# Expert-phase start rearranged: row splitting shared between the scalar engine and GpSimd, half-chunk weight prefetch, fewer whole-row gathers, and hand-offs around the routing

A Trainium2 kernel in raw Bass, reviewed for correctness before it was run.

## The reference

~~~python
import jax, jax.numpy as jnp
from jax import lax
import numpy as np
D_MODEL = 1024
BATCH = 1
SEQ = 512
DEPTH = 1
MEM_LEN = 256
ATT_HEADS = 16
ATT_KV_HEADS = 4
ATT_HEAD_DIM = 64
WINDOW = 128
HG_HEADS = 8
HG_DK = 128
HG_DV = D_MODEL // HG_HEADS
HG_CHUNK = 64
X_HEADS = 4
X_HEAD_DIM = D_MODEL // X_HEADS
N_GROUPS = 4
EXPERTS_PER_GROUP = 8
N_EXPERTS = N_GROUPS * EXPERTS_PER_GROUP
TOP_K = 2
EXPERT_FF = 512
EPS = 1e-6
NEG_BIG = -1e30
F_FLOOR = 1e-30
ATT_Q = ATT_HEADS * ATT_HEAD_DIM
ATT_KV = ATT_KV_HEADS * ATT_HEAD_DIM
HG_K = HG_HEADS * HG_DK
HG_V = HG_HEADS * HG_DV
IN_WIDTHS = (ATT_Q, ATT_KV, ATT_KV, HG_K, HG_K, HG_V, HG_V, D_MODEL, D_MODEL)
P_IN = ATT_Q + 2 * ATT_KV + 2 * HG_K + 2 * HG_V + 2 * D_MODEL
kernel_name = "hybrid_swa_sink_hgrn2_gated_merge_hier_moe"
def rms_norm(x, g):
    xf = x.astype(jnp.float32)
    y = xf * lax.rsqrt(jnp.mean(xf * xf, axis=-1, keepdims=True) + EPS)
    return (y * g.astype(jnp.float32)).astype(x.dtype)
def sliding_window_attention(q, k, v, sinks):
    B, S = q.shape[0], q.shape[1]
    nb = S // WINDOW
    G = ATT_HEADS // ATT_KV_HEADS
    f32 = jnp.float32
    qb = q.reshape(B, nb, WINDOW, ATT_KV_HEADS, G, ATT_HEAD_DIM).astype(f32)
    kb = k.reshape(B, nb, WINDOW, ATT_KV_HEADS, ATT_HEAD_DIM).astype(f32)
    vb = v.reshape(B, nb, WINDOW, ATT_KV_HEADS, ATT_HEAD_DIM).astype(f32)
    def with_prev(t):
        prev = jnp.pad(t[:, :-1], ((0, 0), (1, 0), (0, 0), (0, 0), (0, 0)))
        return jnp.concatenate([prev, t], axis=2)
    kk, vv = with_prev(kb), with_prev(vb)
    s = jnp.einsum('bnqhgd,bnshd->bnhgqs', qb, kk) * (ATT_HEAD_DIM ** -0.5)
    qi = jnp.arange(WINDOW)[:, None]
    kj = jnp.arange(2 * WINDOW)[None, :]
    dist = qi + WINDOW - kj
    blk = jnp.arange(nb)[:, None, None]
    valid = (dist >= 0) & (dist < WINDOW) & ((blk > 0) | (kj >= WINDOW))
    s = jnp.where(valid[None, :, None, None], s, NEG_BIG)
    sink = sinks.astype(f32).reshape(ATT_KV_HEADS, G)[None, None, :, :, None, None]
    m = jnp.maximum(jnp.max(s, axis=-1, keepdims=True), sink)
    p = jnp.where(valid[None, :, None, None], jnp.exp(s - m), 0.0)
    denom = jnp.sum(p, axis=-1, keepdims=True) + jnp.exp(sink - m)
    o = jnp.einsum('bnhgqs,bnshd->bnqhgd', p / denom, vv)
    return o.reshape(B, S, ATT_Q)
def hgrn2_chunkwise(q, k, logf, v):
    B, S = q.shape[0], q.shape[1]
    nc = S // HG_CHUNK
    def to_chunks(t):
        return t.reshape(B, nc, HG_CHUNK, HG_HEADS, t.shape[-1]).transpose(1, 0, 3, 2, 4)
    causal = jnp.tril(jnp.ones((HG_CHUNK, HG_CHUNK), dtype=bool))
    def step(state, xs):
        qc, kc, gc, vc = xs
        b = jnp.cumsum(gc, axis=2)
        o_inter = jnp.einsum('bhtk,bhkv->bhtv', qc * jnp.exp(b), state)
        diff = b[:, :, :, None, :] - b[:, :, None, :, :]
        decay = jnp.where(causal[:, :, None], jnp.exp(jnp.minimum(diff, 0.0)), 0.0)
        a = jnp.einsum('bhtk,bhtsk,bhsk->bhts', qc, decay, kc)
        o_intra = jnp.einsum('bhts,bhsv->bhtv', a, vc)
        b_last = b[:, :, -1:, :]
        new_state = (jnp.exp(b_last[:, :, 0, :])[..., None] * state
                     + jnp.einsum('bhsk,bhsv->bhkv', kc * jnp.exp(jnp.minimum(b_last - b, 0.0)), vc))
        return new_state, o_inter + o_intra
    s0 = jnp.zeros((B, HG_HEADS, HG_DK, HG_DV), jnp.float32)
    _, o = lax.scan(step, s0, (to_chunks(q), to_chunks(k), to_chunks(logf), to_chunks(v)))
    return o.transpose(1, 0, 3, 2, 4).reshape(B, S, HG_HEADS, HG_DV)
def cross_attention(h, memn, w_q, w_kv, w_o):
    B, S = h.shape[0], h.shape[1]
    q = (h @ w_q).reshape(B, S, X_HEADS, X_HEAD_DIM)
    k, v = jnp.split(memn @ w_kv, 2, axis=-1)
    k = k.reshape(B, -1, X_HEADS, X_HEAD_DIM)
    v = v.reshape(B, -1, X_HEADS, X_HEAD_DIM)
    s = jnp.einsum('bqhd,bmhd->bhqm', q, k).astype(jnp.float32) * (X_HEAD_DIM ** -0.5)
    p = jax.nn.softmax(s, axis=-1)
    o = jnp.einsum('bhqm,bmhd->bqhd', p, v.astype(jnp.float32)).reshape(B, S, D_MODEL)
    return o.astype(h.dtype) @ w_o
def hierarchical_moe(h, w_router, b_router, w_gate_up, w_down):
    B, S, D = h.shape
    t = h.reshape(B * S, D)
    logits = (t @ w_router + b_router).astype(jnp.float32)
    g_prob = jax.nn.softmax(logits[:, :N_GROUPS], axis=-1)
    e_logits = logits[:, N_GROUPS:].reshape(-1, N_GROUPS, EXPERTS_PER_GROUP)
    g_top, g_idx = lax.top_k(g_prob, 1)
    e_in = jnp.take_along_axis(e_logits, g_idx[:, :, None], axis=1)[:, 0]
    e_top, e_idx = lax.top_k(e_in, TOP_K)
    e_w = jax.nn.softmax(e_top, axis=-1) * g_top
    eid = g_idx * EXPERTS_PER_GROUP + e_idx
    combine = jnp.sum(jax.nn.one_hot(eid, N_EXPERTS, dtype=jnp.float32) * e_w[..., None], axis=1)
    out = jnp.zeros((B * S, D), jnp.float32)
    for e in range(N_EXPERTS):
        gate, up = jnp.split(t @ w_gate_up[e], 2, axis=-1)
        y = (jax.nn.silu(gate) * up) @ w_down[e]
        out = out + combine[:, e:e + 1] * y.astype(jnp.float32)
    return out.astype(h.dtype).reshape(B, S, D)
def setup_inputs(seed: int = 0) -> dict:
    key = jax.random.key(seed)
    ks = jax.random.split(key, 20)
    n = jax.random.normal
    D = D_MODEL
    return {
        "x": n(ks[0], (BATCH, SEQ, D), jnp.float32),
        "mem": n(ks[1], (BATCH, MEM_LEN, D), jnp.float32),
        "mix_norm": 1.0 + 0.05 * n(ks[2], (DEPTH, D), jnp.float32),
        "w_in": n(ks[3], (DEPTH, D, P_IN), jnp.float32) * D ** -0.5,
        "b_in": 0.02 * n(ks[4], (DEPTH, P_IN), jnp.float32),
        "attn_sinks": 0.5 * n(ks[5], (DEPTH, ATT_HEADS), jnp.float32),
        "hg_lb_logits": 0.5 * n(ks[6], (DEPTH, HG_K), jnp.float32),
        "hg_out_norm": 1.0 + 0.05 * n(ks[7], (DEPTH, HG_DV), jnp.float32),
        "w_out": n(ks[8], (DEPTH, D, D), jnp.float32) * D ** -0.5,
        "cross_norm": 1.0 + 0.05 * n(ks[9], (DEPTH, D), jnp.float32),
        "mem_norm": 1.0 + 0.05 * n(ks[10], (D,), jnp.float32),
        "w_cq": n(ks[11], (DEPTH, D, D), jnp.float32) * D ** -0.5,
        "w_ckv": n(ks[12], (DEPTH, D, 2 * D), jnp.float32) * D ** -0.5,
        "w_co": n(ks[13], (DEPTH, D, D), jnp.float32) * D ** -0.5,
        "ffn_norm": 1.0 + 0.05 * n(ks[14], (DEPTH, D), jnp.float32),
        "w_router": n(ks[15], (DEPTH, D, N_GROUPS + N_EXPERTS), jnp.float32) * D ** -0.5,
        "b_router": 0.01 * n(ks[16], (DEPTH, N_GROUPS + N_EXPERTS), jnp.float32),
        "w_gate_up": n(ks[17], (DEPTH, N_EXPERTS, D, 2 * EXPERT_FF), jnp.float32) * D ** -0.5,
        "w_down": n(ks[18], (DEPTH, N_EXPERTS, EXPERT_FF, D), jnp.float32) * EXPERT_FF ** -0.5,
        "final_norm": 1.0 + 0.05 * n(ks[19], (D,), jnp.float32),
    }
def reference(x, mem, mix_norm, w_in, b_in, attn_sinks, hg_lb_logits, hg_out_norm, w_out,
              cross_norm, mem_norm, w_cq, w_ckv, w_co, ffn_norm, w_router, b_router,
              w_gate_up, w_down, final_norm):
    B, S = x.shape[0], x.shape[1]
    f32 = jnp.float32
    offs = [sum(IN_WIDTHS[:i + 1]) for i in range(len(IN_WIDTHS) - 1)]
    lb_soft = jax.nn.softmax(hg_lb_logits.astype(f32), axis=0)
    lb_all = jnp.cumsum(lb_soft, axis=0) - lb_soft[0]
    memn = rms_norm(mem, mem_norm)
    for l in range(DEPTH):
        h = rms_norm(x, mix_norm[l])
        proj = h @ w_in[l] + b_in[l]
        q_a, k_a, v_a, q_h, f_h, i_h, og_h, g_a, g_h = jnp.split(proj, offs, axis=-1)
        att = sliding_window_attention(
            q_a.reshape(B, S, ATT_HEADS, ATT_HEAD_DIM),
            k_a.reshape(B, S, ATT_KV_HEADS, ATT_HEAD_DIM),
            v_a.reshape(B, S, ATT_KV_HEADS, ATT_HEAD_DIM),
            attn_sinks[l])
        lb = lb_all[l].reshape(HG_HEADS, HG_DK)
        fpre = f_h.astype(f32).reshape(B, S, HG_HEADS, HG_DK)
        f_gate = lb + (1.0 - lb) * jax.nn.sigmoid(fpre)
        logf = jnp.log(jnp.maximum(f_gate, F_FLOOR))
        k_h = (1.0 - lb) * jax.nn.sigmoid(-fpre)
        qh = jax.nn.silu(q_h.astype(f32)).reshape(B, S, HG_HEADS, HG_DK)
        vh = i_h.astype(f32).reshape(B, S, HG_HEADS, HG_DV)
        o_h = hgrn2_chunkwise(qh, k_h, logf, vh)
        hg = rms_norm(o_h, hg_out_norm[l]).reshape(B, S, HG_V) * jax.nn.silu(og_h.astype(f32))
        mix = (jax.nn.sigmoid(g_a.astype(f32)) * att + jax.nn.sigmoid(g_h.astype(f32)) * hg).astype(x.dtype)
        x = x + mix @ w_out[l]
        x = x + cross_attention(rms_norm(x, cross_norm[l]), memn, w_cq[l], w_ckv[l], w_co[l])
        x = x + hierarchical_moe(rms_norm(x, ffn_norm[l]), w_router[l], b_router[l], w_gate_up[l], w_down[l])
    return rms_norm(x, final_norm)
_drawn_inputs = setup_inputs
def setup_inputs(seed=0):
    import zlib
    import numpy as np
    out = dict(_drawn_inputs(seed))
    spreads = {}
    factors = {'attn_sinks': 8.0,
     'cross_norm': 3.005,
     'mem_norm': 2.872,
     'ffn_norm': 2.717,
     'b_router': 6.891}
    for name, (base, spread) in spreads.items():
        noise = np.random.default_rng([zlib.crc32(name.encode()), seed]).standard_normal(out[name].shape)
        drawn = base * np.exp(spread * noise) if base else spread * noise
        out[name] = __import__('jax').numpy.asarray(drawn.astype(out[name].dtype))
    for name, factor in factors.items():
        out[name] = (out[name] * factor).astype(out[name].dtype)
    return out
~~~

## The kernel before

This version passed the check below.

Parts that the change does not touch are left out, as marked.

~~~python
import numpy as np
import concourse.bass as bass
from concourse import mybir
from concourse.alu_op_type import AluOpType as ALU
from contextlib import ExitStack
F32 = mybir.dt.float32
BF16 = mybir.dt.bfloat16
I32 = mybir.dt.int32
U32 = mybir.dt.uint32
ACT = mybir.ActivationFunctionType
AX = mybir.AxisListType
P = 128
SEQ, D, MEM = 512, 1024, 256
NT, MT, KC = SEQ // P, MEM // P, D // P
HEADS, KVH, HD = 16, 4, 64
NJ = 8
XH, XD = 4, 256
NG, EPG, NE, FF = 4, 8, 32, 512
EPS, NEG, FLOOR, BIG = 1e-6, -1e30, 1e-30, 1e38
LN_CUT = 2.0 ** -60
ATT_SCALE, X_SCALE = HD ** -0.5, XD ** -0.5
C_QA, C_KA, C_VA, C_QH, C_FH, C_IH, C_OG, C_GA, C_GH = 0, 1024, 1280, 1536, 2560, 3584, 4608, 5632, 6656
LN_EXP_SET = "natural_log_exp_and_others"
SLOTS = 64
NB = 7
WB = 3
LEVELS = 7
FAR_ROW = 2.0 ** 20
LATE = 2
EARLY, REST = 6, 512
SPLITS = NT * D // REST
PAIRS_OF = ((0, 1), (4, 6), (3, 5))
PAIR_AT = (0, 7, 15)
ITEMS = 22
VALUE_AT = 14
HALF_K, HALF_T = KC // 2, SEQ // 2
class Steps:
    def __init__(self, eng, sem, turn=0, per=0):
        self.eng, self.sem, self.base, self.per, self.n = eng, sem, turn * per, per, 0
# ... lines 40 to 58 left out
def build_kernel(nc, x, mem, mix_norm, w_in, b_in, attn_sinks, hg_lb_logits, hg_out_norm, w_out, cross_norm,
                 mem_norm, w_cq, w_ckv, w_co, ffn_norm, w_router, b_router, w_gate_up, w_down, final_norm, out):
    with ExitStack() as whole:
        def sb(name, shape, dt=F32, ctx=whole):
            return ctx.enter_context(nc.sbuf_tensor(name, shape, dt))
        psum = [whole.enter_context(nc.psum_tensor(f"bank{i}", [P, 512], F32)) for i in range(8)]
# ... lines 65 to 89 left out
        weights_landed = {n: [whole.enter_context(nc.semaphore(f"{n}_landed{i}")) for i in range(WB)]
                          for n in ("gate_up_lo", "gate_up_hi", "down")}
        ring_landed = [whole.enter_context(nc.semaphore(f"ring_landed{q}")) for q in range(4)]
        mem_home, k_home = (nc.dram_tensor(n, (P, KC, MEM), F32, kind="Internal").ap() for n in ("mem_home", "k_home"))
        x_home = nc.dram_tensor("x_home", (P, NT, D), F32, kind="Internal").ap()
        x_away = whole.enter_context(nc.semaphore("x_away"))
        y_dram = nc.dram_tensor("expert_out", ((NE - LATE) * SLOTS, D), F32, kind="Internal").ap()
        x_kept = nc.dram_tensor("x_kept", (P, KC, SEQ), F32, kind="Internal").ap()
# ... lines 98 to 110 left out
        win_landed = [front_scope.enter_context(nc.semaphore(f"win_landed{i}")) for i in range(NB)]
# ... lines 112 to 121 left out
def newton(dve, st, r, a, mean, eps):
# ... lines 123 to 125 left out
    st.link(dve.tensor_tensor(r, r, a, ALU.mult))
def columns(w, n, first=0):
    return w[0].rearrange("(k p) f -> p k f", p=P)[:, :, first + n * P:first + (n + 1) * P]
def token_quarters(h):
    return [[h[:, a * HALF_K:(a + 1) * HALF_K, b * HALF_T:(b + 1) * HALF_T] for b in range(2)] for a in range(2)]
def setup_phase(nc, psum, v):
    g = v
    with ExitStack() as ctx:
        def sb(name, shape, dt=F32):
            return ctx.enter_context(nc.sbuf_tensor(name, shape, dt))
        def sem(name):
            return ctx.enter_context(nc.semaphore(name))
# ... lines 138 to 172 left out
        BLOCKS = KC + 4
        MEM_BANKS = (4, 5, 2, 3)
        @block.sync
        def _(sp):
# ... lines 177 to 182 left out
            weights(0)
            sp.dma_start(x_rows[:], g["x"][0].rearrange("(n p) d -> p n d", p=P)).then_inc(x_landed, 16)
            for n in range(1, BLOCKS):
                weights(n)
# ... lines 187 to 198 left out
        def _(act):
# ... lines 200 to 222 left out
            for k in range(KC):
                act.wait_ge(tr_x, k + 1)
                act.activation(x_t[:, k], psum[4 + k % 2][:], ACT.Copy).then_inc(x_got, 1)
        @block.gpsimd
        def _(pool):
# ... lines 228 to 324 left out
        def _(dve):
# ... lines 326 to 328 left out
            st.link(dve.tensor_tensor(lb_e[:], lb_in[:], lb_in[:], ALU.subtract))
            def root(tiles, cols, first):
                dve.wait_ge(rooted, 2 if first == 0 else 4)
                newton(dve, st, r[:, cols], a[:, cols], ss[:, cols], g["eps"][:, 0:1])
                for t in range(tiles):
# ... lines 334 to 386 left out
def mixer_phase(nc, psum, g):
    ident, eps = g["ident"], g["eps"]
    with ExitStack() as ctx:
        def sb(name, shape, dt=F32, c=ctx):
            return c.enter_context(nc.sbuf_tensor(name, shape, dt))
        mix = g["mix"]
        with ExitStack() as inner:
            def t2(name, shape=(P, SEQ)):
                return [sb(f"{name}{i}", list(shape), c=inner) for i in range(2)]
            def sem(name):
                return inner.enter_context(nc.semaphore(name))
# ... lines 398 to 452 left out
            PROJ, MIX, BANKS_READ, Q_READ = 9, 22, 21, 15
# ... lines 454 to 459 left out
            t_1, t_2, t_3, t_4 = (g["h_sums"][:, i] for i in range(4))
            def both(par, pos):
                return ((e0, qh[par][:]), (gg[par][:], gh), (qa[par][:], ga[par][:]))[pos]
            block = inner.enter_context(nc.Block())
# ... lines 464 to 472 left out
            def _(sp):
                win = g["w_in"][0].rearrange("(k p) f -> p k f", p=P)
                FREED = {0: 7, 1: None, 4: 14, 6: None, 2: 15, 5: 22, 3: None}
# ... lines 476 to 579 left out
            def _(pe):
# ... lines 581 to 648 left out
                def level(l, m, mp):
# ... lines 650 to 665 left out
                    mm.then_inc(lev, 1)
                def transposes(first, last):
                    for i in range(first, last):
                        u, n, half = tiles[i]
# ... lines 670 to 745 left out
            def _(act):
                act.preload_act_table_set(LN_EXP_SET)
                def head_now(t, par, kv):
                    act.activation(now[par][:], g["pack"][:, t, :], ACT.Copy).then_inc(cur, 1)
                    act.activation(kcur[par][:], g["k_dup"][:, kv, :], ACT.Copy).then_inc(k_cur, 1)
                def later(t):
                    return not (isinstance(t, int) and t == 0)
                def read(t, par, pos, i):
# ... lines 754 to 774 left out
                    if c is None:
                        act.activation(dst, bank, ACT.Copy).then_inc(taken, 1)
                    else:
                        if (pos, i) == (0, 3):
# ... lines 779 to 789 left out
                def turn(t, par, m, kv, kvn):
# ... lines 791 to 841 left out
                    act.activation(vh[par][:].rearrange("p c f -> p (c f)"), psum[VALUE_AT % 2][:],
                                   ACT.Copy).then_inc(taken, 1)
                    head(probs_out, 2, 3)
                    act.activation(vcur[par][:], g["v_kv"][:, :, bass.ds(kv * HD, HD)], ACT.Copy).then_inc(v_cur, 1)
                    if not (isinstance(t, int) and t == NJ - 1):
                        head_now(t + 1, 1 - par, kvn)
# ... lines 848 to 868 left out
                def sink_exp(m, mp):
                    act.wait_ge(mxs, m + 1)
                    act.activation(den[:], den[:], ACT.Exp).then_inc(sinke, 1)
                def row_exps(m, mp, first, last):
                    for u, n in units[first:last]:
                        w = slice(P if n == 0 else 0, 2 * P)
                        act.activation(sc[:, u, n, w], sc[:, u, n, w], ACT.Exp, bias=negm[:, u, n:n + 1],
                                       accum_out=rs[:, u, n:n + 1]).then_inc(pex, 1)
                def scaled(m, mp, u):
                    if u == 0:
                        act.wait_ge(den_set, m + 1)
                    for n in range(NT):
                        w = slice(P if n == 0 else 0, 2 * P)
                        act.activation(sc[:, u, n, w], sc[:, u, n, w], ACT.Copy, scale=den[:, u, n:n + 1]).then_inc(pn, 1)
                def state_rows(m, mp):
                    act.wait_ge(ke_tr, m + 1)
                    act.activation(ke_t[:].rearrange("p c k -> p (c k)"), MX1[:], ACT.Copy).then_inc(ke_ev, 1)
                def probs_out(m, mp, *which):
                    for at in which:
                        act.wait_ge(ptr, 4 * m + at + 1)
                        w = 4 if at < 3 else 2
                        act.activation(pt[:, 4 * at:4 * at + w].rearrange("p c t -> p (c t)"),
                                       (SA, SB_)[at % 2][:, 0:w * P], ACT.Copy).then_inc(pev, 1)
                def levels_out(m, mp):
                    act.wait_ge(lev, 7 * m + 2)
                    act.wait_ge(ke_r, 2 * m + 1)
                    first = AL0[:, 0:256].rearrange("p (c t) -> p c t", t=64)
                    second = AL0[:, 256:384].rearrange("p (c t) -> p c t", t=32)
                    act.activation(aa[0:64, :, 64:128], first[0:64], ACT.Copy).then_inc(acc, 1)
                    act.activation(aa[0:32, :, 32:64], second[0:32], ACT.Copy)
                    act.activation(aa[64:96, :, 96:128], second[64:96], ACT.Copy).then_inc(acc, 1)
                def normed(m, mp):
                    act.wait_ge(ost, m + 1)
# ... lines 902 to 1094 left out
def cross_phase(nc, psum, g):
    ident, eps, mix = g["ident"], g["eps"], g["mix"]
    R = g["routing"]
    NR = NG + NE
    with ExitStack() as ctx:
        def sb(name, shape, dt=F32):
            return ctx.enter_context(nc.sbuf_tensor(name, shape, dt))
        def sem(name):
            return ctx.enter_context(nc.semaphore(name))
# ... lines 1104 to 1124 left out
        PAIRS = KC // 2
        DENSE_ITEMS = 2 + 7 * (PAIRS - 1)
        TURNED = [0, 1] + [k for p in range(1, PAIRS) for k in (2 * p + 1, 2 * p)]
# ... lines 1128 to 1136 left out
            sem(n) for n in ("x_scaled", "x_squared", "squares_summed", "mean_mm", "rooted_c"))
        w_r_landed, x_back, gf_landed, w_r_set = sem("w_r_landed"), sem("x_back"), sem("gf_landed"), sem("w_r_scaled")
        scores, maxed, exped, normed, turned, rows, outs, taken = (
            sem(n) for n in ("x_scores", "x_max", "x_exp", "x_probs", "x_turned", "x_rows_s", "x_out", "x_taken"))
        x_steps = sem("x_steps")
        t_summed, w_summed = sem("token_sums"), sem("weight_sums")
        logits_mm, rt, r_exp, counts, back, back_got, back_got_v = (
            sem(n) for n in ("logits", "route_steps", "route_exp", "places", "turned_back", "x_rows_taken", "h_rows_taken"))
        sq_rows, root_s, scaled = sem("rows_squared"), sem("root_s"), sem("h_rows_scaled")
        chosen = sem("chosen")
        consts = sem("route_consts")
        lg = ln[:, NT * NE:NT * NE + NT * NR].rearrange("p (t f) -> p t f", f=NR)
        gp, geq = sb("gp", [P, NT, NG]), sb("geq", [P, NT, NG])
        g1, m1, m2, t1 = (sb(n, [P, NT]) for n in ("g1", "m1", "m2", "t1"))
        e_in, eq, oh1, oh2 = (sb(n, [P, NT, EPG]) for n in ("e_in", "eq", "oh1", "oh2"))
        prod = r[:, 2 * P:3 * P].rearrange("p (t g e) -> p t g e", g=NG, e=EPG)
        sel1, sel2 = R["sel1"][:], R["sel2"][:]
        both = ln[:, 0:NT * NE].rearrange("p (t e) -> p t e", e=NE)
        rev = sb("rev", [P, EPG])
        ROUTE_EXP = (3, 21)
        LOGITS = (psum[2], psum[3], psum[6], psum[7])
        block = ctx.enter_context(nc.Block())
        @block.sync
        def _(sp):
            def weights(pair):
                sp.wait_ge(mm_done, items_of(pair - 2))
                for n in (2 * pair, 2 * pair + 1):
                    src = columns((g["w_out"], g["w_cq"], g["w_co"])[n // KC], n % KC)
                    sp.dma_start(ring[:, n % 4], src).then_inc(landed[n % 4], 16)
# ... lines 1166 to 1171 left out
            for pair in range(8, 10):
                weights(pair)
            load_chunk(sp, g, 0, 0, "gate_up_hi")
            sp.wait_ge(scores, XH)
            load_chunk(sp, g, 1, 1, "gate_up_hi")
            for pair in range(10, 12):
                weights(pair)
            load_chunk(sp, g, 2, 2, "gate_up_lo")
            sp.wait_ge(mm_done, items_of(3 * PAIRS - 1))
            load_chunk(sp, g, 1, 1, "gate_up_lo")
            load_chunk(sp, g, 0, 0, "down")
            load_chunk(sp, g, 2, 2, "gate_up_hi")
            load_chunk(sp, g, 2, 2, "down")
            sp.wait_ge(back_got, KC)
            sp.dma_start(g["x_home"], x_rows[:]).then_inc(g["x_away"], 16)
        @block.gpsimd
        def _(pool):
            pool.iota(rev[:], [[-1, EPG]], base=EPG, channel_multiplier=0,
                      allow_small_or_imprecise_dtypes=True).then_inc(consts, 1)
            def sums_of(pair):
                a, b = ring[:, 2 * pair % 4], ring[:, (2 * pair + 1) % 4]
                n = split_no(pair)
                s_1, s_2, s_4 = w_sums[pair % 2]
                low, high = slice(0, HALF_K), slice(HALF_K, KC)
                if pair >= 2:
                    pool.wait_ge(mm_done, items_of(pair - 2))
# ... lines 1198 to 1222 left out
        def _(pe):
            def block_in(n):
                pe.wait_ge(landed[n % 4], 16 * (3 + n // 4 + 1))
            def bank_of(item):
                if item >= 2:
                    pe.wait_ge(evac, item - 1)
                return psum[item % 2]
            def whole_ks(block, act, ks, first, last, order=range(KC), ready=None):
                item = first_item(block // 2) + block % 2
                for i in ks:
# ... lines 1233 to 1241 left out
            def product(pair, act, i):
# ... lines 1243 to 1263 left out
                mm.then_inc(mm_done, 1)
            def products(pair, act, first, last):
                for i in range(first, last):
                    product(pair, act, i)
# ... lines 1268 to 1297 left out
            def route_rows(i):
# ... lines 1299 to 1305 left out
                if i >= 2:
                    pe.wait_ge(back_got, i - 1)
                for t in range(NT):
                    mm = pe.transpose(psum[4 + i % 2][:, t * P:(t + 1) * P], x_t[:, n, t * P:(t + 1) * P], ident[:])
# ... lines 1310 to 1357 left out
            pe.wait_ge(taken, 8)
            whole_ks(first, o_x, late, 0, KC - 1).then_inc(mm_done, 1)
            whole_ks(second, o_x, late, 0, KC - 1).then_inc(mm_done, 1)
            for pair in range(out + 1, out + PAIRS):
# ... lines 1362 to 1364 left out
                products(pair, o_x, 2, 5)
                route_rows(done + 1)
                products(pair, o_x, 5, 7)
            route_rows(KC - 2)
            route_rows(KC - 1)
            def keep_warm(n):
                for _ in range(n):
                    pe.matmul(psum[1][:], ident[:], x_t[:, 0], start=True, stop=True)
            keep_warm(9)
            pe.wait_ge(chosen, 1)
            pe.matmul(psum[0][:, 0:NE], g["tri"][:], both[:, 0], start=True, stop=True)
            pe.matmul(psum[0][:, NE:NT * NE], g["tri"][:], both[:, 1:NT], start=True, stop=False)
            for u in range(NT - 1, 0, -1):
                mm = pe.matmul(psum[0][:, u * NE:NT * NE], g["ones"][:], both[:, 0:NT - u], start=False, stop=(u == 1))
            mm.then_inc(counts, 1)
            for u in range(NT):
                mm = pe.matmul(psum[2][:, 0:NE], g["ones"][:], both[:, u], start=(u == 0), stop=(u == NT - 1))
            mm.then_inc(counts, 1)
        @block.scalar
        def _(act):
# ... lines 1385 to 1388 left out
            for i, k in enumerate(TURNED):
                act.wait_ge(evac, k + 1 if k < 2 else first_item(k // 2) + (6 if k % 2 else 7))
                act.activation(hg[:, k], x_t[:, k], ACT.Copy, scale=g["g_cross"][:, k:k + 1]).then_inc(hg_set, 1)
                act.activation(sq[:, k], x_t[:, k], ACT.Square).then_inc(squared, 1)
            act.wait_ge(mean_mm, 1)
# ... lines 1394 to 1397 left out
            for h in range(XH):
# ... lines 1399 to 1405 left out
                def rows_of(h):
                    for m in range(MT):
                        act.wait_ge(turned, MT * h + m + 1)
                        if h >= 2:
                            act.wait_ge(outs, 2 * (h - 1))
                        act.activation(pt[h % 2][:, m], psum[4 + m][:], ACT.Copy).then_inc(rows, 1)
                rows_of(h)
            squared_here = 0
            for i, n in enumerate(TURNED):
                act.wait_ge(back, i + 1)
                here = x_rows[:, :, n * P:(n + 1) * P]
                act.activation(here, psum[4 + i % 2][:].rearrange("p (t f) -> p t f", f=P), ACT.Copy).then_inc(back_got, 1)
                act.wait_ge(back_got, i + 1)
                for t in range(NT if i < KC - 2 else 2):
                    if squared_here:
# ... lines 1421 to 1427 left out
            act.activation(r_s[:], ln_s[:], ACT.Exp, scale=-0.5).then_inc(root_s, 1)
            act.wait_ge(rt, 1)
            act.wait_ge(back_got_v, KC)
            for t in range(NT):
                act.activation(h_rows[:, t], h_rows[:, t], ACT.Copy, scale=r_s[:, t:t + 1]).then_inc(scaled, 1)
            act.wait_ge(rt, ROUTE_EXP[0])
            act.activation(gp[:], gp[:], ACT.Exp).then_inc(r_exp, 1)
            act.wait_ge(rt, ROUTE_EXP[1])
            act.activation(t1[:], t1[:], ACT.Exp).then_inc(r_exp, 1)
        @block.vector
        def _(dve):
            def whole_out(block, k, dst, add):
# ... lines 1440 to 1443 left out
                else:
                    dve.tensor_copy(dst[:, k], psum[item % 2][:]).then_inc(evac, 1)
            def products_out(pair, dst, add, first=0, last=7):
                k = 2 * pair % KC
                low, high = slice(0, HALF_T), slice(HALF_T, SEQ)
# ... lines 1449 to 1544 left out
            def rows_scaled(i):
                n = TURNED[i]
                dve.wait_ge(back_got, i + 1)
                c = slice(n * P, (n + 1) * P)
                dve.tensor_tensor(h_rows[:, :, c], x_rows[:, :, c],
# ... lines 1550 to 1560 left out
            for i in range(KC - 2, KC):
                n = TURNED[i]
                dve.wait_ge(back_got, i + 1)
                for t in range(2, NT):
                    here = x_rows[:, t, n * P:(n + 1) * P]
# ... lines 1566 to 1598 left out
            k.link(dve.tensor_reduce(m2[:], eq[:], AX.X, ALU.max))
            first_max(oh2[:], eq[:], m2, EPG)
            k.link(dve.tensor_tensor(t1[:], m2[:], m1[:], ALU.subtract))
            assert k.n == ROUTE_EXP[1], k.n
            k.did(dve.tensor_tensor(sel1.rearrange("p t (g e) -> p t g e", e=EPG), grp,
                                    oh1[:].unsqueeze(2).broadcast_to([P, NT, NG, EPG]), ALU.mult))
            k.did(dve.tensor_tensor(sel2.rearrange("p t (g e) -> p t g e", e=EPG), grp,
                                    oh2[:].unsqueeze(2).broadcast_to([P, NT, NG, EPG]), ALU.mult))
            k.sync()
            dve.tensor_tensor(both, sel1, sel2, ALU.add).then_inc(chosen, 1)
            dve.wait_ge(r_exp, 2)
            k.link(dve.tensor_reduce(g1[:], gp[:], AX.X, ALU.add))
            k.link(dve.reciprocal(g1[:], g1[:]))
            k.link(dve.tensor_scalar(m1[:], t1[:], 1.0, None, ALU.add))
            k.link(dve.reciprocal(m1[:], m1[:]))
            k.did(dve.tensor_tensor(R["weight_1"][:], m1[:], g1[:], ALU.mult))
            k.link(dve.tensor_tensor(t1[:], t1[:], m1[:], ALU.mult))
            k.link(dve.tensor_tensor(R["weight_2"][:], t1[:], g1[:], ALU.mult))
            dve.wait_ge(counts, 1)
# ... lines 1618 to 1625 left out
CHUNKS = {"gate_up_lo": ("w_gate_up", 0, 0), "gate_up_hi": ("w_gate_up", 1, 1), "down": ("w_down", None, 2)}
def load_chunk(eng, g, e, w, name):
    source, half, at = CHUNKS[name]
    dst = g["weights"][w][at][:]
# ... lines 1630 to 1635 left out
    eng.dma_start(dst, src).then_inc(g["weights_landed"][name][w], 16)
def load_gate_up(eng, g, e, w):
    load_chunk(eng, g, e, w, "gate_up_lo")
    load_chunk(eng, g, e, w, "gate_up_hi")
def load_down(eng, g, e, w):
    load_chunk(eng, g, e, w, "down")
def expert_phase(nc, psum, g):
    ident, h_rows = g["ident"], g["h_rows"]
    R = g["routing"]
    y_dram = g["y_dram"]
    y_over = nc.dram_tensor("over_out", (NE * (SEQ - SLOTS), D), F32, kind="Internal").ap()
    FC = FF // P
    with ExitStack() as ctx:
        def sb(name, shape, dt=F32, c=ctx):
            return c.enter_context(nc.sbuf_tensor(name, shape, dt))
        def sem(name, c=ctx):
            return c.enter_context(nc.semaphore(name))
# ... lines 1653 to 1698 left out
        def turn_rows(pe, bank):
# ... lines 1700 to 1702 left out
            return mm
        def gate_up(pe, q, w, bank, ks):
            for k in ks:
                k_half, c = divmod(k, KC // 2)
# ... lines 1707 to 1729 left out
                              yy_q[n * SLOTS:(n + 1) * SLOTS, :]).then_inc(stored, 16)
        with ExitStack() as inner:
            def s2(name):
                return [sem(f"{name}{i}") for i in range(2)]
            gu_lo, gu_hi, dn = (g["weights_landed"][n] for n in ("gate_up_lo", "gate_up_hi", "down"))
            picked, gathered, xr_got, turned, gath_got, gu_mm, ex, used, hid, dn_mm, y_got = (
                sem(n) for n in ("picked", "rows_gathered", "gathered_taken", "rows_turned", "rows_taken",
                                        "gate_up_mm", "gate_exp", "gate_steps", "hidden", "down_mm", "y_got"))
            hid_turned, hid_got = sem("hidden_turned"), sem("hidden_taken")
            table_steps, e_base_set, maxrow, maxrow_got = (
                sem(n) for n in ("table_steps", "e_base_set", "places_max_late_choice", "longest_turned_late_turned"))
            split, x_again = sem("rows_split"), sem("x_again")
            stored = s2("y_stored")
            longest_set = sem("longest_set")
            over_stored = sem("over_stored")
            late_got = sem("late_rows_taken")
            G, R_, U, Y, T = psum[0], psum[1], (psum[2], psum[3]), (psum[4], psum[5]), (psum[6], psum[7])
            PAIRS = NE // 2
            def after(eng, s, n):
                if not isinstance(n, int) or n > 0:
                    eng.wait_ge(s, n)
            FIRST, EACH, LOOPS = 8, 6, 3
            def over_experts(eng, turn):
                for e in range(FIRST):
                    turn(e, e % 2, e % WB, e // 2, e // WB)
                with eng.Fori(0, LOOPS) as i:
                    for n in range(EACH):
                        e = FIRST + n
                        turn(EACH * i + e, e % 2, e % WB, EACH // 2 * i + e // 2, EACH // WB * i + e // WB)
                for e in range(FIRST + EACH * LOOPS, NE):
                    turn(e, e % 2, e % WB, e // 2, e // WB)
            def sync_main(sp):
                def turn(e, q, w, i, j):
                    if not (isinstance(e, int) and e >= NE - WB):
                        sp.wait_ge(gu_mm, e + 1)
                        load_gate_up(sp, g, e + WB, w)
                    if not (isinstance(e, int) and (e < 1 or e - 1 >= NE - WB)):
                        sp.wait_ge(dn_mm, e)
                        load_down(sp, g, e - 1 + WB, (w - 1) % WB)
                over_experts(sp, turn)
                sp.wait_ge(gathered, EARLY)
                sp.wait_ge(split, 4 * SPLITS)
                sp.dma_start(h_rows[:], g["x_home"]).then_inc(x_again, 16)
                last["final_gain"](sp)
            def tensor_main(pe):
                def gather_of(e, q):
                    pe.wait_ge(picked, e + 1)
                    after(pe, xr_got, e)
                    if isinstance(e, int) and e == EARLY:
                        pe.wait_ge(split, 4 * SPLITS)
                    gather(pe, q, R_, whole_rows(e)).then_inc(gathered, 1)
                def rows_of(e):
                    pe.wait_ge(xr_got, e + 1)
                    turn_rows(pe, G).then_inc(turned, 1)
                gather_of(0, 0)
                rows_of(0)
                gather_of(1, 1)
                def hidden_of(e, q):
                    pe.wait_ge(hid, e + 1)
                    after(pe, hid_got, e - 1)
                    turn_hidden(pe, q, T[q]).then_inc(hid_turned, 1)
                def down_of(e, q, w, j):
                    pe.wait_ge(hid_got, e + 1)
                    pe.wait_ge(dn[w], 16 * j + 16)
                    after(pe, y_got, e - 1)
                    down(pe, q, w, Y[q], swapped=isinstance(e, int) and e == NE - 1).then_inc(dn_mm, 1)
# ... lines 1796 to 1803 left out
                            at = j if n == 0 else 1 - j
                            mm = pe.matmul(R_[at * SLOTS:(at + 1) * SLOTS, t * P:(t + 1) * P], late_sel[:, t, j], ident[:],
                                           start=True, stop=True)
                    mm.then_inc(maxrow_got, 1)
                def turn(e, q, w, i, j):
                    pe.wait_ge(gath_got, e + 1)
                    after(pe, hid, e - 1)
                    first = isinstance(e, int) and e == 0
                    pe.wait_ge(gu_lo[w], 16 * j + 16)
                    gate_up(pe, q, w, U[q], range(0, 4))
                    if not first:
                        hidden_of(e - 1, 1 - q)
                    pe.wait_ge(gu_hi[w], 16 * j + 16)
                    gate_up(pe, q, w, U[q], range(4, KC)).then_inc(gu_mm, 1)
                    if not (isinstance(e, int) and e >= NE - 1):
                        rows_of(e + 1)
                    if not (isinstance(e, int) and e >= NE - 2):
                        gather_of(e + 2, q)
                    else:
                        late_table(e - (NE - 2))
                    if not first:
                        down_of(e - 1, 1 - q, (w - 1) % WB, j if w else j - 1)
                    if isinstance(e, int) and e == 2:
# ... lines 1827 to 1833 left out
            def scalar_main(act):
                act.preload_act_table_set(LN_EXP_SET)
                def take(e, q):
                    act.wait_ge(turned, e + 1)
                    after(act, gu_mm, e - 1)
                    act.activation(xg[q][:].rearrange("p c h s -> p (c h s)"), G[:], ACT.Copy).then_inc(gath_got, 1)
                def gathered_rows(e):
                    act.wait_ge(gathered, e + 1)
                    after(act, turned, e)
                    act.activation(xr[:], R_[:], ACT.Copy).then_inc(xr_got, 1)
                def rows_out(e, q, i):
                    act.wait_ge(dn_mm, e + 1)
                    if isinstance(e, int) and e >= NE - LATE:
                        act.wait_ge(stored[1], 16 * (PAIRS - 1))
                        for n in range(2):
                            rows = slice((q ^ n) * SLOTS, (q ^ n) * SLOTS + SLOTS)
                            act.activation(late_yy[n][rows, :], Y[q][rows, :], ACT.Copy).then_inc(y_got if n else late_got, 1)
                        return
                    after(act, stored[q], 16 * i)
                    act.activation(yy[q][:], Y[q][:], ACT.Copy).then_inc(y_got, 1)
                def hidden_rows(e, q):
                    act.wait_ge(hid_turned, e + 1)
# ... lines 1856 to 1868 left out
                        late_rows_of(1)
                    if not (isinstance(e, int) and e == 0):
                        rows_out(e - 1, 1 - q, i + q - 1)
                    if isinstance(e, int) and e == NE - 2:
                        late_rows_of(0)
                def late_rows_of(n):
                    act.wait_ge(maxrow_got, n + 2)
                    act.wait_ge(dn_mm, NE - 2)
                    act.activation(late_turned[n].rearrange("p t s -> p (t s)"), R_[:], ACT.Copy).then_inc(late_got, 1)
                gathered_rows(0)
                take(0, 0)
                gathered_rows(1)
                over_experts(act, turn)
                for q in range(2):
                    act.wait_ge(stored[q], 16 * (PAIRS - 1))
                longest = over["longest"](act)
                hidden_rows(NE - 1, 1)
                rows_out(NE - 1, 1, PAIRS - 1)
                return longest
            TABLE = 37
# ... lines 1889 to 1920 left out
            def gpsimd_main(pool):
# ... lines 1922 to 1929 left out
                              allow_small_or_imprecise_dtypes=True).then_inc(e_base_set, 1)
                    pool.iota(row_of[rows, :], [[2 * SLOTS, NE]], base=half, channel_multiplier=2,
                              allow_small_or_imprecise_dtypes=True).then_inc(e_base_set, 1)
                pool.wait_ge(e_base_set, 5)
                pool.wait_ge(g["x_away"], 16)
                for n in range(SPLITS):
                    t, c = divmod(n, D // REST)
                    c = slice(c * REST, (c + 1) * REST)
                    rest = left[:]
                    pool.tensor_copy(pieces[0][:, t, c], h_rows[:, t, c]).then_inc(split, 1)
                    pool.wait_ge(split, 4 * n + 1)
                    pool.tensor_tensor(rest, h_rows[:, t, c], pieces[0][:, t, c], ALU.subtract).then_inc(split, 1)
                    pool.wait_ge(split, 4 * n + 2)
                    pool.tensor_copy(pieces[1][:, t, c], rest).then_inc(split, 1)
                    pool.wait_ge(split, 4 * n + 3)
                    pool.tensor_tensor(pieces[2][:, t, c], rest, pieces[1][:, t, c], ALU.subtract).then_inc(split, 1)
                pool.wait_ge(split, 4 * SPLITS)
                half_rows = y_dram.rearrange("r (h c) -> (r h) c", h=2)[:, :]
                pool.wait_ge(table_steps, TABLE)
                for e in range(NE - LATE):
                    pool.wait_ge(y_got, e + 1)
                    pool.indirect_dma_start(out=half_rows, out_offset=bass.IndirectOffsetOnAxis(ap=row_at[:, e:e + 1], axis=0),
                                            in_=yy[e % 2][:], in_offset=None, bounds_check=2 * (NE - LATE) * SLOTS - 1,
                                            oob_is_err=False).then_inc(stored[e % 2], 16)
            def vector_main(dve):
                def choose(e, q):
# ... lines 1956 to 1971 left out
                    dve.tensor_tensor(hh[q][:], hh[q][:], up, ALU.mult).then_inc(hid, 1)
                    if isinstance(e, int) and e == NE - 4:
                        late_choice()
                def longest_place():
                    dve.wait_ge(maxrow_got, 1)
                    k = Steps(dve, table_steps, 1, TABLE)
                    k.link(dve.tensor_reduce(at1[0:1, 0:1], T[1][0:1, 0:P], AX.X, ALU.max))
                    dve.tensor_copy(R["longest"][:], at1[0:1, 0:1]).then_inc(longest_set, 1)
                def late_choice():
                    dve.wait_ge(split, 4 * SPLITS)
                    for t in range(NT):
                        for j in range(LATE):
                            e = NE - LATE + j
                            last_one = dve.tensor_scalar(late_sel[:, t, j], g["slot_row"][:], R["at_slot"][:, t, e:e + 1],
                                                         late_weight[:, t, j:j + 1], ALU.is_equal, ALU.mult)
                    last_one.then_inc(maxrow, 1)
                choose(0, 0)
                choose(1, 1)
                row_table(dve)
# ... lines 1991 to 2020 left out
def overflow_pass(nc, psum, g, v, ctx):
    R = g["routing"]
# ... lines 2023 to 2028 left out
    FC = FF // P
    PASSES = SEQ // SLOTS - 1
# ... lines 2031 to 2033 left out
    used = ctx.enter_context(nc.semaphore("over_steps"))
    LOADS = len(range(0, NE, WB))
    G, R_, U, Y, T = psum[0], psum[1], psum[2], psum[4], psum[6]
# ... lines 2037 to 2053 left out
    def tensor_over(pe, longest):
        def turn(p, e, n):
# ... lines 2056 to 2059 left out
            pe.wait_ge(got, n + NE + 1)
            pe.wait_ge(landed["gate_up_lo"], 16 * (n + LOADS) + 16)
            pe.wait_ge(landed["gate_up_hi"], 16 * (n + LOADS) + 16)
            gate_up(pe, 0, 0, U, range(KC)).then_inc(gu_mm, 1)
            pe.wait_ge(hid, n + NE + 1)
            turn_hidden(pe, 0, T).then_inc(hid_turned, 1)
# ... lines 2066 to 2069 left out
    def scalar_over(act, longest):
        act.sem_inc(stored, 32)
        def turn(p, e, n):
            act.wait_ge(gathered, n + NE + 1)
            act.activation(xr[:], R_[:], ACT.Copy).then_inc(xr_got, 1)
            act.wait_ge(turned, n + NE + 1)
            act.activation(xg[:].rearrange("p c h s -> p (c h s)"), G[:], ACT.Copy).then_inc(got, 1)
            act.wait_ge(gu_mm, n + NE + 1)
            act.activation(ee[:], U[:, 0:FF // 2], ACT.Exp, scale=-1.0).then_inc(ex, 1)
            act.wait_ge(hid_turned, n + NE + 1)
            take_hidden(act, 0, T).then_inc(hid_got, 1)
            act.wait_ge(dn_mm, n + NE + 1)
            act.activation(yy[:], Y[:], ACT.Copy).then_inc(y_got, 1)
            row = bass.ds(act.snap(n * SLOTS), SLOTS)
            act.wait_ge(y_got, n + NE + 1)
# ... lines 2085 to 2105 left out
def finish_phase(nc, psum, g, v, ctx):
    x_rows, eps, R = g["h_rows"], g["eps"], g["routing"]
    y_dram, y_stored = v["y_dram"], v["stored"]
    def sb(name, shape, dt=F32):
        return ctx.enter_context(nc.sbuf_tensor(name, shape, dt))
    def sem(name):
        return ctx.enter_context(nc.semaphore(name))
# ... lines 2113 to 2120 left out
    EARLY_ROWS = NE - LATE
# ... lines 2122 to 2149 left out
    def tensor_last(pe):
# ... lines 2151 to 2153 left out
        def own_rows(t):
            pe.wait_ge(summed, t + 1)
            for n, bank in enumerate(sum_banks(t)):
                pe.matmul(bank[:], g["ident"][:], x_rows[:, t, n * 512:(n + 1) * 512], start=False, stop=True).then_inc(pe_summed, 1)
        pe.wait_ge(v["late_got"], 2 + LATE)
        pe.wait_ge(v["y_got"], NE)
# ... lines 2160 to 2199 left out
_INS = ["x", "mem", "mix_norm", "w_in", "b_in", "attn_sinks", "hg_lb_logits", "hg_out_norm", "w_out", "cross_norm",
        "mem_norm", "w_cq", "w_ckv", "w_co", "ffn_norm", "w_router", "b_router", "w_gate_up", "w_down", "final_norm"]
def kernel(**inputs):
# ... lines 2203 to 2206 left out
    for name in _INS:
        a = np.ascontiguousarray(inputs[name])
        arrays[f"in_{name}"] = a
        args.append(nc.dram_tensor(f"in_{name}", a.shape, mybir.dt.from_np(a.dtype), kind="ExternalInput").ap())
    out = nc.dram_tensor("out", (1, SEQ, D), F32, kind="ExternalOutput").ap()
# ... lines 2212 to 2215 left out
~~~

## The change

The change shortens the start of the expert phase. ScalarE now makes the first of the three pieces of `h_rows`, so GpSimd has three steps per slice instead of four, and the full-precision gathers can stop after three experts. Each lower gate/up half is reloaded as soon as its own matmuls finish, and the gather for expert 1 sits between the two halves of expert 0. The copy of `x_rows` to `x_home` is issued ahead of three weight loads, and the routing hand-off to TensorE reuses the step counter `rt`.

~~~diff
--- before.py
+++ after.py
@@ -26,9 +26,9 @@
 WB = 3
 LEVELS = 7
 FAR_ROW = 2.0 ** 20
 LATE = 2
-EARLY, REST = 6, 512
+EARLY, REST = 3, 512
 SPLITS = NT * D // REST
 PAIRS_OF = ((0, 1), (4, 6), (3, 5))
 PAIR_AT = (0, 7, 15)
 ITEMS = 22
@@ -1142,9 +1142,8 @@
         t_summed, w_summed = sem("token_sums"), sem("weight_sums")
         logits_mm, rt, r_exp, counts, back, back_got, back_got_v = (
             sem(n) for n in ("logits", "route_steps", "route_exp", "places", "turned_back", "x_rows_taken", "h_rows_taken"))
         sq_rows, root_s, scaled = sem("rows_squared"), sem("root_s"), sem("h_rows_scaled")
-        chosen = sem("chosen")
         consts = sem("route_consts")
         lg = ln[:, NT * NE:NT * NE + NT * NR].rearrange("p (t f) -> p t f", f=NR)
         gp, geq = sb("gp", [P, NT, NG]), sb("geq", [P, NT, NG])
         g1, m1, m2, t1 = (sb(n, [P, NT]) for n in ("g1", "m1", "m2", "t1"))
@@ -1152,9 +1151,9 @@
         prod = r[:, 2 * P:3 * P].rearrange("p (t g e) -> p t g e", g=NG, e=EPG)
         sel1, sel2 = R["sel1"][:], R["sel2"][:]
         both = ln[:, 0:NT * NE].rearrange("p (t e) -> p t e", e=NE)
         rev = sb("rev", [P, EPG])
-        ROUTE_EXP = (3, 21)
+        ROUTE_EXP, ROUTE_CHOSEN = (3, 21), 24
         LOGITS = (psum[2], psum[3], psum[6], psum[7])
         block = ctx.enter_context(nc.Block())
         @block.sync
         def _(sp):
@@ -1178,13 +1177,13 @@
                 weights(pair)
             load_chunk(sp, g, 2, 2, "gate_up_lo")
             sp.wait_ge(mm_done, items_of(3 * PAIRS - 1))
             load_chunk(sp, g, 1, 1, "gate_up_lo")
+            sp.wait_ge(back_got, KC)
+            sp.dma_start(g["x_home"], x_rows[:]).then_inc(g["x_away"], 16)
             load_chunk(sp, g, 0, 0, "down")
             load_chunk(sp, g, 2, 2, "gate_up_hi")
             load_chunk(sp, g, 2, 2, "down")
-            sp.wait_ge(back_got, KC)
-            sp.dma_start(g["x_home"], x_rows[:]).then_inc(g["x_away"], 16)
         @block.gpsimd
         def _(pool):
             pool.iota(rev[:], [[-1, EPG]], base=EPG, channel_multiplier=0,
                       allow_small_or_imprecise_dtypes=True).then_inc(consts, 1)
@@ -1370,9 +1369,9 @@
             def keep_warm(n):
                 for _ in range(n):
                     pe.matmul(psum[1][:], ident[:], x_t[:, 0], start=True, stop=True)
             keep_warm(9)
-            pe.wait_ge(chosen, 1)
+            pe.wait_ge(rt, ROUTE_CHOSEN)
             pe.matmul(psum[0][:, 0:NE], g["tri"][:], both[:, 0], start=True, stop=True)
             pe.matmul(psum[0][:, NE:NT * NE], g["tri"][:], both[:, 1:NT], start=True, stop=False)
             for u in range(NT - 1, 0, -1):
                 mm = pe.matmul(psum[0][:, u * NE:NT * NE], g["ones"][:], both[:, 0:NT - u], start=False, stop=(u == 1))
@@ -1604,9 +1603,10 @@
                                     oh1[:].unsqueeze(2).broadcast_to([P, NT, NG, EPG]), ALU.mult))
             k.did(dve.tensor_tensor(sel2.rearrange("p t (g e) -> p t g e", e=EPG), grp,
                                     oh2[:].unsqueeze(2).broadcast_to([P, NT, NG, EPG]), ALU.mult))
             k.sync()
-            dve.tensor_tensor(both, sel1, sel2, ALU.add).then_inc(chosen, 1)
+            k.did(dve.tensor_tensor(both, sel1, sel2, ALU.add))
+            assert k.n == ROUTE_CHOSEN, k.n
             dve.wait_ge(r_exp, 2)
             k.link(dve.tensor_reduce(g1[:], gp[:], AX.X, ALU.add))
             k.link(dve.reciprocal(g1[:], g1[:]))
             k.link(dve.tensor_scalar(m1[:], t1[:], 1.0, None, ALU.add))
@@ -1735,8 +1735,9 @@
             picked, gathered, xr_got, turned, gath_got, gu_mm, ex, used, hid, dn_mm, y_got = (
                 sem(n) for n in ("picked", "rows_gathered", "gathered_taken", "rows_turned", "rows_taken",
                                         "gate_up_mm", "gate_exp", "gate_steps", "hidden", "down_mm", "y_got"))
             hid_turned, hid_got = sem("hidden_turned"), sem("hidden_taken")
+            gu_lo_mm, first_piece = sem("gate_up_lo_mm"), sem("first_piece")
             table_steps, e_base_set, maxrow, maxrow_got = (
                 sem(n) for n in ("table_steps", "e_base_set", "places_max_late_choice", "longest_turned_late_turned"))
             split, x_again = sem("rows_split"), sem("x_again")
             stored = s2("y_stored")
@@ -1760,31 +1761,32 @@
                     turn(e, e % 2, e % WB, e // 2, e // WB)
             def sync_main(sp):
                 def turn(e, q, w, i, j):
                     if not (isinstance(e, int) and e >= NE - WB):
+                        sp.wait_ge(gu_lo_mm, e + 1)
+                        load_chunk(sp, g, e + WB, w, "gate_up_lo")
                         sp.wait_ge(gu_mm, e + 1)
-                        load_gate_up(sp, g, e + WB, w)
+                        load_chunk(sp, g, e + WB, w, "gate_up_hi")
                     if not (isinstance(e, int) and (e < 1 or e - 1 >= NE - WB)):
                         sp.wait_ge(dn_mm, e)
                         load_down(sp, g, e - 1 + WB, (w - 1) % WB)
                 over_experts(sp, turn)
                 sp.wait_ge(gathered, EARLY)
-                sp.wait_ge(split, 4 * SPLITS)
+                sp.wait_ge(split, 3 * SPLITS)
                 sp.dma_start(h_rows[:], g["x_home"]).then_inc(x_again, 16)
                 last["final_gain"](sp)
             def tensor_main(pe):
                 def gather_of(e, q):
                     pe.wait_ge(picked, e + 1)
                     after(pe, xr_got, e)
                     if isinstance(e, int) and e == EARLY:
-                        pe.wait_ge(split, 4 * SPLITS)
+                        pe.wait_ge(split, 3 * SPLITS)
                     gather(pe, q, R_, whole_rows(e)).then_inc(gathered, 1)
                 def rows_of(e):
                     pe.wait_ge(xr_got, e + 1)
                     turn_rows(pe, G).then_inc(turned, 1)
                 gather_of(0, 0)
                 rows_of(0)
-                gather_of(1, 1)
                 def hidden_of(e, q):
                     pe.wait_ge(hid, e + 1)
                     after(pe, hid_got, e - 1)
                     turn_hidden(pe, q, T[q]).then_inc(hid_turned, 1)
@@ -1809,10 +1811,12 @@
                     pe.wait_ge(gath_got, e + 1)
                     after(pe, hid, e - 1)
                     first = isinstance(e, int) and e == 0
                     pe.wait_ge(gu_lo[w], 16 * j + 16)
-                    gate_up(pe, q, w, U[q], range(0, 4))
-                    if not first:
+                    gate_up(pe, q, w, U[q], range(0, 4)).then_inc(gu_lo_mm, 1)
+                    if first:
+                        gather_of(1, 1)
+                    else:
                         hidden_of(e - 1, 1 - q)
                     pe.wait_ge(gu_hi[w], 16 * j + 16)
                     gate_up(pe, q, w, U[q], range(4, KC)).then_inc(gu_mm, 1)
                     if not (isinstance(e, int) and e >= NE - 1):
@@ -1874,8 +1878,13 @@
                 def late_rows_of(n):
                     act.wait_ge(maxrow_got, n + 2)
                     act.wait_ge(dn_mm, NE - 2)
                     act.activation(late_turned[n].rearrange("p t s -> p (t s)"), R_[:], ACT.Copy).then_inc(late_got, 1)
+                act.wait_ge(g["x_away"], 16)
+                for n in range(SPLITS):
+                    t, c = divmod(n, D // REST)
+                    c = slice(c * REST, (c + 1) * REST)
+                    act.activation(pieces[0][:, t, c], h_rows[:, t, c], ACT.Copy).then_inc(first_piece, 1)
                 gathered_rows(0)
                 take(0, 0)
                 gathered_rows(1)
                 over_experts(act, turn)
@@ -1935,16 +1944,17 @@
                 for n in range(SPLITS):
                     t, c = divmod(n, D // REST)
                     c = slice(c * REST, (c + 1) * REST)
                     rest = left[:]
-                    pool.tensor_copy(pieces[0][:, t, c], h_rows[:, t, c]).then_inc(split, 1)
-                    pool.wait_ge(split, 4 * n + 1)
+                    pool.wait_ge(first_piece, n + 1)
+                    if n:
+                        pool.wait_ge(split, 3 * n)
                     pool.tensor_tensor(rest, h_rows[:, t, c], pieces[0][:, t, c], ALU.subtract).then_inc(split, 1)
-                    pool.wait_ge(split, 4 * n + 2)
+                    pool.wait_ge(split, 3 * n + 1)
                     pool.tensor_copy(pieces[1][:, t, c], rest).then_inc(split, 1)
-                    pool.wait_ge(split, 4 * n + 3)
+                    pool.wait_ge(split, 3 * n + 2)
                     pool.tensor_tensor(pieces[2][:, t, c], rest, pieces[1][:, t, c], ALU.subtract).then_inc(split, 1)
-                pool.wait_ge(split, 4 * SPLITS)
+                pool.wait_ge(split, 3 * SPLITS)
                 half_rows = y_dram.rearrange("r (h c) -> (r h) c", h=2)[:, :]
                 pool.wait_ge(table_steps, TABLE)
                 for e in range(NE - LATE):
                     pool.wait_ge(y_got, e + 1)
@@ -1977,9 +1987,9 @@
                     k = Steps(dve, table_steps, 1, TABLE)
                     k.link(dve.tensor_reduce(at1[0:1, 0:1], T[1][0:1, 0:P], AX.X, ALU.max))
                     dve.tensor_copy(R["longest"][:], at1[0:1, 0:1]).then_inc(longest_set, 1)
                 def late_choice():
-                    dve.wait_ge(split, 4 * SPLITS)
+                    dve.wait_ge(split, 3 * SPLITS)
                     for t in range(NT):
                         for j in range(LATE):
                             e = NE - LATE + j
                             last_one = dve.tensor_scalar(late_sel[:, t, j], g["slot_row"][:], R["at_slot"][:, t, e:e + 1],
~~~

## The check

The check is the build for the chip, then a run in the instruction-level simulator with its race detector on. The run must end, and the outputs must be finite and agree with the reference within bounds. The ways it can end:

A. it passes
B. a data race: two accesses to the same memory (SBUF, PSUM or DRAM) that nothing orders, a PSUM bank conflict among them
C. a semaphore race: a wait that different increments can meet, or an increment or clear that is not ordered with a wait and can change what the wait sees
D. deadlock or hang: instructions wait on each other for ever, whether the build finds the cycle, the simulator stops, or the run times out
E. NaN or inf turns up in an output or on the way
F. wrong values: finite, but they differ from the reference by more than the check allows
G. a read of memory that was never written or still holds another tile's data, or an access out of bounds
H. the build refuses the kernel: no space, an operand or instruction that the hardware rules do not allow, or a check of the builder such as low-precision accumulation
I. the chip stops the program with an error

## The review, before the run

**Row split, the riskiest area.** `SPLITS` is 4·1024/512 = 8.
- ScalarE makes eight increments of `first_piece`. GpSimd waits `first_piece >= n + 1`, so it never reads a slice of `pieces[0]` early.
- GpSimd increments `split` three times per slice, 24 in all. The four visible waits for the whole split (`sync_main`, `gather_of`, `gpsimd_main`, `late_choice`) all became `3 * SPLITS`. A leftover `4 * SPLITS` in a hidden line would hang, but none is visible.
- `left` is reused on every trip. The new `if n: pool.wait_ge(split, 3 * n)` orders its rewrite after the previous trip's last read. Waits at `3n+1` and `3n+2` cover the two read-after-write steps.

**Memory behind `pieces`.** The old code waited on `x_away` before writing the pieces, presumably because they can share space with `x_rows`. ScalarE now has its own `act.wait_ge(g["x_away"], 16)`, and GpSimd keeps its wait.

**`h_rows`.** ScalarE reads what it scaled in the cross phase. The old GpSimd read had no visible wait on that scaling either, so both rely on the end of the earlier block.

The later overwrite from `x_home` waits for `gathered >= 3` and `split >= 24`. The first covers the whole-row gathers 0 to 2. The second covers GpSimd's reads and, through `first_piece`, ScalarE's.

**`EARLY = 3`.** This lies inside the static prefix `FIRST = 8`, so `e == EARLY` is still met by a Python integer. `gather_of(3, 1)` runs in turn 1 and waits for 24. The split needs only ScalarE's opening copies and the `x_home` DMA, so there is no cycle through TensorE.

**Start order.**
- TensorE does gather 0, then `rows_of(0)`, then the low half of expert 0.
- It then runs `gather_of(1, 1)`, which needs `picked >= 2` and `xr_got >= 1`.
- ScalarE does its copies, `gathered_rows(0)`, `take(0, 0)`, then waits for `gathered >= 2`. TensorE supplies that before it needs `xr_got >= 2` in `rows_of(1)`. No circular wait.
- The gather writes `R_` (bank 1) between the two halves accumulating in `U[0]` (bank 2). Neither the banks nor the accumulation bits meet. `R_` was read out before `xr_got` reached 1.

**Weight prefetch.** `k_half, c = divmod(k, KC // 2)` puts k 0 to 3 in the low chunk, so `gu_lo_mm` marks its last reader.
- `gate_up` already returned an instruction taking `then_inc`.
- `gu_lo_mm` reaches 32, while waits go only to 29. Loop trips use the same `e + 1` arithmetic as `gu_mm`.
- TensorE has already waited for the slot's previous load, so two loads never share a landing semaphore in flight.
- SP waits in the order low, high, then down of e−1, which is the order TensorE produces.
- The overflow pass counts landed loads and `gu_mm`, and neither total changes.

**Routing.** The count is asserted at 21. `sel1` and `sel2` make 23, and `both` makes 24, matching `ROUTE_CHOSEN`. VectorE increments `rt` in order, so 24 means `both` is written. ScalarE's waits at 1, 3 and 21 come earlier and do not move. The following `link` waits for 25, which covers `both` too.

**`x_home` store.** It keeps its `back_got >= KC` wait. The three loads behind it are not needed to reach that value, because every ring pair was issued before. Delaying those loads only makes reuse of their space safer.

**Numerics and operands.** Copy with a bf16 SBUF output is legal on ScalarE. The residual is taken from the rounded piece actually stored, so the split compensates for its rounding. Experts 3 to 5 now use the same path as experts 6 and above. `Copy` needs no special table; the Trainium skill's "ScalarE: Activation LUTs" page lists it among the cheap functions in every set.

**Least trust:** the three-engine hand-off over `pieces`, `left` and `h_rows`, because some allocations and possible other waits are hidden. Every visible path closes.

Chances: A 87%, B 4%, C 2%, D 3%, E 0.5%, F 1%, G 1%, H 1%, I 0.5%.

Forecast: A.

## The result

The version passed the check. It also gave the right result on a Trainium2 chip.

## Which parts matter

Each of these was run through the same check:

- the change without its part at lines 1878 to 1981 (from `gathered_rows(0)`) of the kernel before: failed with a data race ("RaceCondition: Single-core race (core 0) / READ(x_rows) without proper synchronization with prior op WRITE(x_rows) which is Pool instruction #419, but this READ is only synchronized with Pool instructions through #418. / Prior Instruction I-9731 :  PL TensorCopy out=[dt.bfloat16@x_rows_set+3072:[[8192, 128], [1, 512]]] in=[dt.float32@kv_rows_set+3072:[[4096, 128], [1, 512]]]  update:S[rows_split]++1")

## Why

The riskiest place is the row split, because its step count changed and several engines wait on the total.

**The count.** `SPLITS` is 4·1024/512 = 8. GpSimd now makes three increments of `split` per slice, so the total is 24. The visible waits for the whole split, in `sync_main`, `gather_of`, `gpsimd_main` and `late_choice`, all ask for `3 * SPLITS`.

The run with a part left out shows why both sides had to move together. With lines 1878 to 1981 left as in the kernel before, GpSimd makes four increments per slice, 32 in all. The waits in `gather_of` and `sync_main` still ask for 24, and 24 is six slices, n = 0 to 5. The next Pool instruction is the first copy of slice n = 6, where `divmod(6, 2)` gives t = 3, c = 0, at element 3·1024 = 3072.

The race message names that write: a TensorCopy to `x_rows_set+3072` from `kv_rows_set+3072`, with the reader "only synchronized with Pool instructions through #418". The message does not name the reading engine. A read of a piece after `gather_of(EARLY, ...)` fits it.

The opposite slip, a `4 * SPLITS` left on one waiter, would ask for 32 of 24 and never be met (not run).

**The first piece.** ScalarE writes `pieces[0]` and increments `first_piece`. GpSimd waits `pool.wait_ge(first_piece, n + 1)` before it subtracts, and its own increments follow, so `split >= 24` also covers all eight ScalarE copies. Without that wait the subtraction would read a slice of `pieces[0]` that nothing orders after its write (not run).

**Shared memory.** The message shows bf16 piece data written inside `x_rows_set`, so `pieces[0]` does reuse the space of `x_rows`. The store `sp.dma_start(g["x_home"], x_rows[:])` must therefore finish first, and ScalarE has `act.wait_ge(g["x_away"], 16)` for this. Without it, the writes could meet the DMA's reads (not run).

**`left`.** One buffer serves all slices. The old copy into `pieces[0]` and its wait at `4 * n + 1` ordered the rewrite. That copy left GpSimd, and `if n: pool.wait_ge(split, 3 * n)` took over the ordering (not run without it).

**Reload of `h_rows`.** It waits for `gathered >= 3`, which covers the whole-row gathers 0 to 2, and for `split >= 24`, which covers the split's reads.

**Half-chunk loads.** `range(0, 4)` reads only the low chunk, so `gu_lo_mm` follows that chunk's last reader. It reaches 32, and the waits go up to 29. TensorE has already waited for the landing of the chunk being replaced.

**The moved gather.** In code order ScalarE does `gathered_rows(0)`, `take(0, 0)` and `gathered_rows(1)`. TensorE supplies gather 1 before it needs `xr_got >= 2` in `rows_of(1)`, so no cycle forms. The gather writes bank 1 while expert 0 accumulates in bank 2. The Trainium skill's "PSUM — Partial Sum Buffer" page confines the clearing of accumulation bits to the written bank, so the open sum survives.

**Routing.** The asserted 21, two selections and `both` make 24. The build evaluates `assert k.n == ROUTE_CHOSEN, k.n`, so a wrong constant would have stopped it there.

The runs do not settle whether each smaller part is needed on its own. The half-chunk loads, the moved gather, the earlier store and the `rt` hand-off were not run separately.

## On a chip

The version also gave the right result on a Trainium2 chip, so the simulator's pass is not alone in this case; that rests on the stated result. Nothing shown gives a time on the chip, so whether the rearranged start is faster is open.

## The review in hindsight

The forecast was right. The step that decided it was the count: "GpSimd increments `split` three times per slice, 24 in all", set against the four visible waits for the whole split. The run with a part left out failed at exactly this pairing, with waits of 24 against 32 increments.

The review also put its least trust in "the three-engine hand-off over `pieces`, `left` and `h_rows`", which is the area where that run raced. Its guess that the pieces "can share space with `x_rows`" was hedged, since the allocation is left out, and the race message confirms it for the write it names.

The review worked out only one direction of a count slip, a leftover `4 * SPLITS` that would hang. The other direction, a waiter that asks for fewer steps than the producer makes, can pass too soon and race. That does not affect the verdict, because the review checked that both sides agree.

## What to carry to other kernels

When the number of increments per trip of a producer changes, recompute the total and compare it with every wait for completion on every engine. A completion wait below the producer's actual total can pass early: in the run with a part left out, 24 against 32 let a reader go after six of eight slices, and the race detector reported the first write of the seventh. To place such a report in the loop, turn the element offset in the message back into the slice index and compare it with the count that the waiter asked for.
